# A change to a kernel

A Trainium2 kernel in Tile. Each change is traced through the code before it is run; then its result is given, and at the end why.

## The inputs

From the reference program:

~~~python
D_MODEL = 2048
BATCH = 1
SEQ = 256
DEPTH = 1
N_META = 16
POOL_WIDTH = 1024
POOL_GROUPS = 4
POOL_WINDOWS = (2, 4, 8, 16)
POOL_GC = POOL_WIDTH // POOL_GROUPS
CONV_WIDTH = 1024
CONV_K = 3
N_BRANCH = 2
IN_COLS = POOL_WIDTH + 3 * CONV_WIDTH + N_BRANCH * D_MODEL
PEER_HEADS = 8
PEER_QDIM = 256
PEER_HALF = PEER_QDIM // 2
N_KEYS = 128
N_EXPERTS = N_KEYS * N_KEYS
PEER_TOPK = 16
PEER_BLOCK = 128
DN_ALPHA = (2.0 * DEPTH) ** 0.25
DN_BETA = (8.0 * DEPTH) ** -0.25
LN_EPS = 1e-5
kernel_name = "hybrid_pool_shortconv_peer_deepnorm_block"
_drawn_inputs = setup_inputs
def setup_inputs(seed: int = 0) -> dict:
    key = jax.random.key(seed)
    ks = jax.random.split(key, 24)
    f32 = jnp.float32
    L = DEPTH
    def nrm(k, shape, scale):
        return jax.random.normal(k, shape, f32) * scale
    return {
        "x": nrm(ks[0], (BATCH, SEQ, D_MODEL), 1.0),
        "meta_tokens": nrm(ks[1], (N_META, D_MODEL), 1.0),
        "ln_in_g": 1.0 + nrm(ks[2], (D_MODEL,), 0.02),
        "ln_in_b": nrm(ks[3], (D_MODEL,), 0.02),
        "w_in": nrm(ks[4], (L, D_MODEL, IN_COLS), D_MODEL ** -0.5),
        "pool_w": nrm(ks[5], (L, POOL_GROUPS, POOL_GC, POOL_GC), POOL_GC ** -0.5),
        "pool_scale": 1.0 + nrm(ks[6], (L, POOL_WIDTH), 0.02),
        "pool_proj": nrm(ks[7], (L, POOL_WIDTH, D_MODEL), POOL_WIDTH ** -0.5),
        "conv_w": nrm(ks[8], (L, CONV_K, 1, CONV_WIDTH), CONV_K ** -0.5),
        "conv_b": nrm(ks[9], (L, CONV_WIDTH), 0.02),
        "conv_proj": nrm(ks[10], (L, CONV_WIDTH, D_MODEL), CONV_WIDTH ** -0.5),
        "w_out": nrm(ks[11], (L, D_MODEL, D_MODEL), DN_BETA * D_MODEL ** -0.5),
        "ln1_g": 1.0 + nrm(ks[12], (L, D_MODEL), 0.02),
        "ln1_b": nrm(ks[13], (L, D_MODEL), 0.02),
        "peer_wq": nrm(ks[14], (L, D_MODEL, PEER_HEADS * PEER_QDIM), D_MODEL ** -0.5),
        "peer_keys_1": nrm(ks[15], (L, PEER_HEADS, N_KEYS, PEER_HALF), PEER_HALF ** -0.5),
        "peer_keys_2": nrm(ks[16], (L, PEER_HEADS, N_KEYS, PEER_HALF), PEER_HALF ** -0.5),
        "expert_u": nrm(ks[17], (L, N_EXPERTS, D_MODEL), D_MODEL ** -0.5),
        "expert_v": nrm(ks[18], (L, N_EXPERTS, D_MODEL), DN_BETA * PEER_HEADS ** -0.5),
        "ln2_g": 1.0 + nrm(ks[19], (L, D_MODEL), 0.02),
        "ln2_b": nrm(ks[20], (L, D_MODEL), 0.02),
    }
def setup_inputs(seed=0):
    import zlib
    import numpy as np
    out = dict(_drawn_inputs(seed))
    spreads = {}
    factors = {'meta_tokens': 3.034,
     'pool_scale': 6.683,
     'conv_b': 6.623,
     'ln2_g': 8.5,
     'ln2_b': 8.361,
     'ln_in_b': 3.259}
    for name, (base, spread) in spreads.items():
        noise = np.random.default_rng([zlib.crc32(name.encode()), seed]).standard_normal(out[name].shape)
        drawn = base * np.exp(spread * noise) if base else spread * noise
        out[name] = __import__('jax').numpy.asarray(drawn.astype(out[name].dtype))
    for name, factor in factors.items():
        out[name] = (out[name] * factor).astype(out[name].dtype)
    return out
~~~

## The kernel

This version passes the check below. Lines that stand in the diff are not repeated here, as marked.

~~~python
from contextlib import ExitStack
import concourse.bass as bass
import concourse.tile as tile
from concourse import mybir
from concourse._compat import with_exitstack
from concourse.masks import make_identity
F32 = mybir.dt.float32
F32R = mybir.dt.float32r
I32 = mybir.dt.int32
U32 = mybir.dt.uint32
AF = mybir.ActivationFunctionType
OP = mybir.AluOpType
AX = mybir.AxisListType
PSUM = bass.MemoryType.PSUM
P = 128
D = 2048
KD = D // P
T = 256
NT = T // P
META = 16
TT = T + META
WINDOWS = (2, 4, 8, 16)
NCH = 8
HEADS = 8
TOPK = 16
NKEY = 128
NCT = 2 * HEADS
ALPHA = 2.0 ** 0.25
EPS = 1e-5
LOWEST = -3.4e38
SEG = [(0, 16), (1, 8), (2, 5), (3, 4), (4, 3), (5, 2), (6, 2), (7, 2)]
# ... lines 32 to 51 stand in the diff
        nc.scalar.copy(hi, full)
        lo_part(lo, full, hi)
    def load(src, shape=None):
# ... lines 55 to 61 stand in the diff
            nc.scalar.copy(hi, raw[:, s])
            lo_part(lo, raw[:, s], hi, lo_eng)
            yield hi, lo
    def mm3(ps, whi, wlo, xhi, xlo, first, last):
# ... lines 66 to 71 stand in the diff
    ident = const.tile([P, P], F32, name="ident")
# ... lines 73 to 80 stand in the diff
        nc.gpsimd.tensor_tensor(r[:n], r[:n], neghalf[:n], op=OP.pow)
        return r
    def stats(st, src, c, n):
        nc.vector.bn_stats(out=st[:n, c, :], in_=src)
    def st_tile():
        return const.tile([P, 4, 6], F32, name="st", bufs=4)
    def mean_rstd(st, n):
        mv = const.tile([P, 2], F32, name="mv", bufs=4)
        nc.vector.bn_aggr(out=mv[:n], in_=st[:n])
# ... lines 90 to 99 stand in the diff
            for c in range(2):
                nc.sync.dma_start(res[:, t, c * 1024:(c + 1) * 1024],
                                  x[t * P:(t + 1) * P, c * 1024:(c + 1) * 1024])
        nc.sync.dma_start(sm, small)
        scale_c = sm[:, 0:8]
        conv_w = sm[:, 8:32].rearrange("p (k c) -> p k c", k=3)
        conv_b = sm[:, 32:40]
        g_in = sm[:, 40:56]
        b_in = sm[:, 56:72]
        make_identity(nc, ident)
        nc.gpsimd.iota(iota, pattern=[[1, P]], base=0, channel_multiplier=0,
                       allow_small_or_imprecise_dtypes=True)
        nc.gpsimd.memset(neghalf, -0.5)
        for src, n, in ((mt[:META], META), (res[:, 0], P), (res[:, 1], P)):
            st = st_tile()
            for c in range(4):
                stats(st, src[:, c * 512:(c + 1) * 512], c, n)
            mv, r = mean_rstd(st, n)
            normalize(nc.vector, src, src, mv, r, n)
        h_hi = pers.tile([P, KD, TT], F32R, name="h_hi")
        h_lo = pers.tile([P, KD, TT], F32R, name="h_lo")
        for k in range(KD):
            ps = ps_mm()
            ks = slice(k * P, (k + 1) * P)
            nc.tensor.transpose(ps[:, 0:META], mt[:META, ks], ident[:META, :META])
            for t in range(NT):
                nc.tensor.transpose(ps[:, META + t * P:META + (t + 1) * P], res[:, t, ks], ident)
            ht = a2.tile([P, TT], F32, name="ht", bufs=2)
            nc.scalar.activation(ht, ps[:, :TT], AF.Identity, bias=b_in[:, k:k + 1], scale=g_in[:, k:k + 1])
            nc.vector.tensor_copy(h_hi[:, k], ht)
            lo_part(h_lo[:, k], ht, h_hi[:, k])
        lg = lnp.tile([P, D], F32, name="lng")
        lb = lnp.tile([P, D], F32, name="lnb")
        wi = [0]
        def in_tile(cols0):
            ps = ps_mm()
# ... lines 136 to 142 stand in the diff
                    mm3(ps[:, :n], hi[:, cs], lo[:, cs], h_hi[:, k, cols0:], h_lo[:, k, cols0:],
                        k == 0, k == KD - 1)
            return ps[:, :n]
        ya_hi = a1.tile([P, NCH, T], F32R, name="ya_hi")
        ya_lo = a1.tile([P, NCH, T], F32R, name="ya_lo")
        yb_hi = a1.tile([P, NCH, T], F32R, name="yb_hi")
        yb_lo = a1.tile([P, NCH, T], F32R, name="yb_lo")
        pooled = {}
        for g, w in enumerate(WINDOWS):
            a = a2.tile([P, 2, TT], F32, name="a")
            for j in range(2):
                nc.scalar.copy(a[:, j], in_tile(0))
            prev, width = a, 1
            while width < w:
                cur = a2.tile([P, 2, TT], F32, name="win", bufs=2)
                lo_t = 2 * width - 1
                nc.vector.tensor_tensor(cur[:, :, lo_t:], prev[:, :, lo_t:],
                                        prev[:, :, lo_t - width:TT - width], op=OP.add)
                prev, width = cur, 2 * width
            po = a2.tile([P, 2, T], F32, name="po", bufs=1)
            nc.vector.scalar_tensor_tensor(po, prev[:, :, META:], 1.0 / w, a[:, :, META:],
                                           op0=OP.mult, op1=OP.subtract)
            p_hi = a2.tile([P, 2, T], F32R, name="p_hi", bufs=2)
            p_lo = a2.tile([P, 2, T], F32R, name="p_lo", bufs=2)
            split(p_hi, p_lo, po)
            pooled[g] = (p_hi, p_lo)
            if g == 0:
                praw = load(pool_w, lambda t: t.rearrange("p a b -> p (a b)"))
                bcast_row(lg, lin_g)
                bcast_row(lb, lin_b)
                for t in range(NT):
                    nc.gpsimd.tensor_tensor(res[:, t], res[:, t], lg, op=OP.mult)
# ... lines 175 to 181 stand in the diff
                        ps = ps_mm()
                        for ck in range(2):
                            o = (gg % 2) * 512 + ck * 256 + dt * P
                            mm3(ps[:, :T], hi[:, o:o + P], lo[:, o:o + P],
                                pooled[gg][0][:, ck], pooled[gg][1][:, ck], ck == 0, ck == 1)
                        n = gg * 2 + dt
                        y = a2.tile([P, T], F32, name="y")
                        nc.vector.tensor_scalar(y, ps[:, :T], scale_c[:, n:n + 1], None, op0=OP.mult)
                        split(ya_hi[:, n], ya_lo[:, n], y)
        for c in range(NCH):
            zh = a2.tile([P, TT], F32, name="zh", bufs=1)
            nc.scalar.copy(zh, in_tile(0))
            z = a2.tile([P, TT], F32, name="z", bufs=1)
            nc.vector.tensor_tensor(z, in_tile(0), zh, op=OP.mult)
            cv = a2.tile([P, T], F32, name="cv", bufs=1)
            nc.vector.tensor_scalar(cv, z[:, META - 2:TT - 2], conv_w[:, 0, c:c + 1], conv_b[:, c:c + 1],
                                    op0=OP.mult, op1=OP.add)
            for k in (1, 2):
                nc.vector.scalar_tensor_tensor(cv, z[:, META - 2 + k:TT - 2 + k], conv_w[:, k, c:c + 1], cv,
# ... lines 201 to 208 stand in the diff
            nc.scalar.activation(g0, in_tile(META), AF.Sigmoid)
# ... lines 210 to 216 stand in the diff
                    mm3(ps[:, :T], hi[:, cs], lo[:, cs], xh[:, k], xl[:, k], k == 0, k == NCH - 1)
                pss.append(ps)
            nc.vector.tensor_tensor(g0, pss[0][:, :T], g0, op=OP.mult)
            nc.vector.tensor_tensor(g1, pss[1][:, :T], g1, op=OP.mult)
            nc.vector.tensor_tensor(g0, g0, g1, op=OP.add)
# ... lines 222 to 350 stand in the diff
            ps = ps_mm()
            for i in range(3):
                nc.tensor.transpose(ps[:, i * P:(i + 1) * P], ijf[:, i], ident)
# ... lines 354 to 395 stand in the diff
                    mm3(ps[:, :T], hi[:, cs], lo[:, cs], x_hi[:, k, :T], x_lo[:, k, :T], k == 0, k == KD - 1)
            gl = gelp.tile([P, T], F32, name="gl")
# ... lines 398 to 417 stand in the diff
                    for t in range(NT):
                        ts = slice(t * P, (t + 1) * P)
                        for st_, mv_, lab in ((c_hi, hi, 0), (c_hi, lo, 1), (c_lo, hi, 2)):
                            for c in range(2):
                                cs = slice(c * 512, (c + 1) * 512)
                                nc.tensor.matmul(pss[t][c], st_[:, ts], mv_[:, cs],
                                                 start=first and lab == 0, stop=last and lab == 2)
            for t in range(NT):
# ... lines 426 to 453 stand in the diff
        bcast_row(lb2, ln2_b)
        for t in range(NT):
            st = st_tile()
            for c in range(4):
                stats(st, res[:, t, c * 512:(c + 1) * 512], c, P)
# ... lines 459 to 469 stand in the diff
    from concourse.bass_utils import run_bass_kernel_spmd as run
    def c(a):
        return np.ascontiguousarray(a)
    i = {k: np.asarray(v) for k, v in inputs.items()}
    w = i["w_in"][0].reshape(KD, P, 64, P).transpose(2, 1, 0, 3)
    order = list(range(8))
    for n in range(8):
        order += [8 + n, 24 + n, 16 + n]
    for n in range(16):
        order += [32 + n, 48 + n]
    w = c(w[order]).reshape(64, P, D)
    small = c(np.concatenate([
        i["pool_scale"][0].reshape(8, P).T,
        i["conv_w"][0, :, 0].reshape(3 * 8, P).T,
        i["conv_b"][0].reshape(8, P).T,
        i["ln_in_g"].reshape(KD, P).T,
        i["ln_in_b"].reshape(KD, P).T,
    ], axis=1))
    pool_w = c(i["pool_w"][0].reshape(4, 2, P, 256).transpose(2, 0, 1, 3)).reshape(P, D)
    def by_m(a):
        return a.reshape(8, P, KD, P).transpose(2, 1, 0, 3)
    projs = c(np.stack([by_m(i["pool_proj"][0]), by_m(i["conv_proj"][0])], axis=2)).reshape(KD, P, D)
# ... lines 492 to 498 stand in the diff
        "projs": projs, "w_out": by_chunk(i["w_out"][0]), "wq": by_chunk(i["peer_wq"][0]), "keys": keys,
        "eu": eu, "ev": c(i["expert_v"][0]),
        "ln1_g": c(i["ln1_g"][0]), "ln1_b": c(i["ln1_b"][0]),
        "ln2_g": c(i["ln2_g"][0]), "ln2_b": c(i["ln2_b"][0]),
        "lin_g": c(i["ln_in_g"]), "lin_b": c(i["ln_in_b"]),
    }
    nc = bacc.Bacc("TRN2", target_bir_lowering=False, num_devices=1, dynamic_dma_scratch_size=1024)
    args = {n: nc.dram_tensor(f"in_{n}", a.shape, mybir.dt.from_np(a.dtype), kind="ExternalInput").ap()
            for n, a in arrays.items()}
    out = nc.dram_tensor("out_y", (T, D), F32, kind="ExternalOutput").ap()
    with tile.TileContext(nc) as tc:
        block(tc, out=out, **args)
    r = run(nc, [{f"in_{n}": a for n, a in arrays.items()}], core_ids=[0])
    return r.results[0]["out_y"].reshape(1, T, D)
~~~

## The check

Each version is built for the chip and then run in the instruction-level simulator with its race detector on. The run must end, and the outputs must be finite and agree with the reference within bounds. A version can fail by a data race, a semaphore race, a deadlock, NaN or inf, wrong values, a read of memory that it has not written, or a refusal by the build. The simulator fills memory that was never written with NaN and refuses most reads of bytes that still belong to an earlier tile. Tile gives a tile its slot at its first write; tiles of one tag take their slots in the order in which the code first writes them, while other ready work may be reordered; a deadlock over slots is found when the kernel is built.

## Change 1, to the kernel above

~~~diff
--- before.py
+++ after.py
@@ -32,20 +32,23 @@
 NCAND = 50
 NB = 4
 NBLK = NKEY // NB
-LEAD = 4
-HALF_I = NKEY // 2
+LEAD = 18
+PIECES = (16, 48, 16, 48)
 @with_exitstack
 def block(ctx, tc, x, meta, w_in, small, pool_w, projs, w_out, wq, keys, eu, ev,
           ln1_g, ln1_b, ln2_g, ln2_b, lin_g, lin_b, out):
     nc = tc.nc
-    const = ctx.enter_context(tc.tile_pool(name="const", bufs=1))
-    pers = ctx.enter_context(tc.tile_pool(name="pers", bufs=1))
-    raws = ctx.enter_context(tc.tile_pool(name="raws", bufs=3))
-    parts = ctx.enter_context(tc.tile_pool(name="parts", bufs=3))
+    def pool(stack, name, bufs, side="left"):
+        return stack.enter_context(tc.tile_pool(name=name, bufs=bufs, side=side, reuse_waits="tile"))
+    const = pool(ctx, "const", 1)
+    pers = pool(ctx, "pers", 1)
+    raws = pool(ctx, "raws", 3)
     mm = ctx.enter_context(tc.tile_pool(name="mm", bufs=4, space=PSUM))
     accp = ctx.enter_context(tc.tile_pool(name="accp", bufs=1, space=PSUM))
     def ps_mm():
         return mm.tile([P, 512], F32, name="mm")
+    def ps_acc(t, c):
+        return accp.tile([P, 512], F32, name=f"acc{t}{c}")
     def lo_part(lo, full, hi, eng=None):
         (eng or nc.vector).tensor_tensor(lo, full, hi.bitcast(F32), op=OP.subtract)
     def split(hi, lo, full):
@@ -55,7 +58,7 @@
         t = raws.tile([P, 2, 1024], F32, name="raw")
         nc.sync.dma_start(t if shape is None else shape(t), src)
         return t
-    def halves(raw, lo_eng=None):
+    def halves(parts, raw, lo_eng=None):
         for s in range(2):
             hi = parts.tile([P, 1024], F32R, name="whi")
             lo = parts.tile([P, 1024], F32R, name="wlo")
@@ -66,6 +69,10 @@
         nc.tensor.matmul(ps, whi, xhi, start=first, stop=False)
         nc.tensor.matmul(ps, whi, xlo, start=False, stop=False)
         nc.tensor.matmul(ps, wlo, xhi, start=False, stop=last)
+    def mm3x(ps, xhi, xlo, whi, wlo, first, last):
+        nc.tensor.matmul(ps, xhi, whi, start=first, stop=False)
+        nc.tensor.matmul(ps, xhi, wlo, start=False, stop=False)
+        nc.tensor.matmul(ps, xlo, whi, start=False, stop=last)
     def bcast_row(t, src):
         nc.sync.dma_start(t, bass.AP(tensor=src.tensor, offset=src.offset, ap=[[0, P], [1, D]]))
     res = pers.tile([P, NT, D], F32, name="res")
@@ -73,8 +80,10 @@
     iota = const.tile([P, P], F32, name="iota")
     neghalf = const.tile([P, 1], F32, name="neghalf")
     sm = const.tile([P, 72], F32, name="sm")
-    keys_hi = const.tile([P, NCT, NKEY], F32R, name="keys_hi")
-    keys_lo = const.tile([P, NCT, NKEY], F32R, name="keys_lo")
+    i_T = const.tile([P, T], F32, name="i_T")
+    j_T = const.tile([P, T], F32, name="j_T")
+    g_hiT = const.tile([P, T], F32, name="g_hiT")
+    g_loT = const.tile([P, T], F32, name="g_loT")
     def rstd_of(mv, n):
         r = const.tile([P, 1], F32, name="rstd", bufs=4)
         nc.vector.tensor_scalar(r[:n], mv[:n, 1:2], EPS, None, op0=OP.add)
@@ -90,10 +99,14 @@
         return mv, rstd_of(mv, n)
     def normalize(eng, dst, src, mv, r, n):
         eng.tensor_scalar(dst, src, mv[:n, 0:1], r[:n], op0=OP.subtract, op1=OP.mult)
+    p_ln = ExitStack()
+    lnp = pool(p_ln, "lnp", 1, "right")
+    p_m = ExitStack()
+    mp = pool(p_m, "mp", 1, "right")
     with ExitStack() as pa:
-        lnp = pa.enter_context(tc.tile_pool(name="lnp", bufs=1))
-        a1 = pa.enter_context(tc.tile_pool(name="a1", bufs=1))
-        a2 = pa.enter_context(tc.tile_pool(name="a2", bufs=1))
+        parts = pool(pa, "parts", 3)
+        a1 = pool(pa, "a1", 1)
+        a2 = pool(pa, "a2", 1)
         mt = lnp.tile([P, D], F32, name="lng")
         nc.sync.dma_start(mt[:META], meta)
         for t in range(NT):
@@ -136,7 +149,7 @@
             n = TT - cols0
             raw = load(w_in[wi[0]], lambda t: t.rearrange("p a b -> p (a b)"))
             wi[0] += 1
-            for s, (hi, lo) in enumerate(halves(raw)):
+            for s, (hi, lo) in enumerate(halves(parts, raw)):
                 for kk in range(8):
                     k = s * 8 + kk
                     cs = slice(kk * P, (kk + 1) * P)
@@ -175,7 +188,7 @@
                     nc.gpsimd.tensor_tensor(res[:, t], res[:, t], lb, op=OP.add)
             if g % 2 == 1:
                 if g == 1:
-                    pw = halves(praw)
+                    pw = halves(parts, praw)
                 hi, lo = next(pw)
                 for gg in (g - 1, g):
                     for dt in range(2):
@@ -201,8 +214,8 @@
                                                op0=OP.mult, op1=OP.add)
             nc.vector.tensor_tensor(cv, in_tile(META), cv, op=OP.mult)
             split(yb_hi[:, c], yb_lo[:, c], cv)
-        m_hi = a1.tile([P, KD, T], F32R, name="m_hi")
-        m_lo = a1.tile([P, KD, T], F32R, name="m_lo")
+        m_hi = mp.tile([P, KD, T], F32R, name="m_hi")
+        m_lo = mp.tile([P, KD, T], F32R, name="m_lo")
         for m in range(KD):
             praw = load(projs[m], lambda t: t.rearrange("p a b -> p (a b)"))
             g0 = a2.tile([P, T], F32, name="g0", bufs=2)
@@ -210,7 +223,7 @@
             g1 = a2.tile([P, T], F32, name="g1", bufs=2)
             nc.scalar.activation(g1, in_tile(META), AF.Sigmoid)
             pss = []
-            for (hi, lo), (xh, xl) in zip(halves(praw), ((ya_hi, ya_lo), (yb_hi, yb_lo))):
+            for (hi, lo), (xh, xl) in zip(halves(parts, praw), ((ya_hi, ya_lo), (yb_hi, yb_lo))):
                 ps = ps_mm()
                 for k in range(NCH):
                     cs = slice(k * P, (k + 1) * P)
@@ -222,129 +235,141 @@
             split(m_hi[:, m], m_lo[:, m], g0)
         bcast_row(lg, ln1_g)
         bcast_row(lb, ln1_b)
-        def row_major(weights, c, t, xh, xl, ps):
+    with ExitStack() as pw:
+        parts = pool(pw, "parts", 8 + 3)
+        def two_tiles(weights, xh, xl, lo_engs, done):
+            kept, ps = [], {}
+            def use(t, n):
+                c, s = divmod(n, 8)
+                if s == 0:
+                    ps[t] = ps_acc(t, c % 2)
+                hi, lo = kept[n]
+                ts = slice(t * P, (t + 1) * P)
+                for kk in range(2):
+                    k = s * 2 + kk
+                    cs = slice(kk * 512, (kk + 1) * 512)
+                    mm3x(ps[t], xh[:, k, ts], xl[:, k, ts], hi[:, cs], lo[:, cs], k == 0, k == KD - 1)
+                if s == 7:
+                    done(t, c, ps[t])
+            for n in range(32 + 8):
+                if n < 32:
+                    if n % 2 == 0:
+                        raw = load(weights[n // 8, n % 8 // 2], lambda v: v.rearrange("p a b -> p (a b)"))
+                        gen = halves(parts, raw, lo_engs(n))
+                    kept.append(next(gen))
+                    use(0, n)
+                if n >= 8:
+                    use(1, n - 8)
+        st1 = [st_tile(), st_tile()]
+        x_hi = pers.tile([P, KD, TT], F32R, name="h_hi")
+        x_lo = pers.tile([P, KD, TT], F32R, name="h_lo")
+        def out_done(t, c, ps):
+            cs = slice(c * 512, (c + 1) * 512)
+            nc.vector.scalar_tensor_tensor(res[:, t, cs], res[:, t, cs], ALPHA, ps, op0=OP.mult, op1=OP.add)
+            stats(st1[t], res[:, t, cs], c, P)
+            if c < 3:
+                return
+            mv, r = mean_rstd(st1[t], P)
+            ts = slice(t * P, (t + 1) * P)
             for q in range(4):
-                raw = load(weights[c, q], lambda v: v.rearrange("p a b -> p (a b)"))
-                for s, (hi, lo) in enumerate(halves(raw)):
-                    for kk in range(2):
-                        k = q * 4 + s * 2 + kk
-                        cs = slice(kk * 512, (kk + 1) * 512)
-                        ts = slice(t * P, (t + 1) * P)
-                        mm3x(ps, xh[:, k, ts], xl[:, k, ts], hi[:, cs], lo[:, cs], k == 0, k == KD - 1)
-        def mm3x(ps, xh, xl, hi, lo, first, last):
-            nc.tensor.matmul(ps, xh, hi, start=first, stop=False)
-            nc.tensor.matmul(ps, xh, lo, start=False, stop=False)
-            nc.tensor.matmul(ps, xl, hi, start=False, stop=last)
-        for t in range(NT):
-            st = st_tile()
-            for c in range(4):
-                ps = ps_mm()
-                row_major(w_out, c, t, m_hi, m_lo, ps)
-                cs = slice(c * 512, (c + 1) * 512)
-                nc.vector.scalar_tensor_tensor(res[:, t, cs], res[:, t, cs], ALPHA, ps, op0=OP.mult, op1=OP.add)
-                stats(st, res[:, t, cs], c, P)
-            mv, r = mean_rstd(st, P)
-            normalize(nc.vector, res[:, t], res[:, t], mv, r, P)
-            nc.vector.tensor_tensor(res[:, t], res[:, t], lg, op=OP.mult)
-            nc.vector.tensor_tensor(res[:, t], res[:, t], lb, op=OP.add)
-    x_hi = pers.tile([P, KD, TT], F32R, name="h_hi")
-    x_lo = pers.tile([P, KD, TT], F32R, name="h_lo")
-    pb = ctx.enter_context(tc.tile_pool(name="pb", bufs=1))
-    gelp = ctx.enter_context(tc.tile_pool(name="gelp", bufs=NB * LEAD + 2))
-    coefp = ctx.enter_context(tc.tile_pool(name="coefp", bufs=NB + 1))
-    ohp = ctx.enter_context(tc.tile_pool(name="ohp", bufs=2))
-    i_T = pb.tile([P, T], F32, name="i_T")
-    j_T = pb.tile([P, T], F32, name="j_T")
-    g_hiT = pb.tile([P, T], F32R, name="g_hiT")
-    g_loT = pb.tile([P, T], F32, name="g_loT")
-    with ExitStack() as pt:
-        tk = pt.enter_context(tc.tile_pool(name="tk", bufs=1))
-        tk2 = pt.enter_context(tc.tile_pool(name="tk2", bufs=2))
-        kraw = [load(keys[s], lambda v: v.rearrange("p a b -> p (a b)")[:, :1024]) for s in range(2)]
-        for s in range(2):
-            kh = keys_hi.rearrange("p a b -> p (a b)")[:, s * 1024:(s + 1) * 1024]
-            kl = keys_lo.rearrange("p a b -> p (a b)")[:, s * 1024:(s + 1) * 1024]
-            split(kh, kl, kraw[s][:, 0])
-        def to_xT(t):
-            for q in range(4):
+                cs = slice(q * 512, (q + 1) * 512)
+                nc.vector.scalar_tensor_tensor(res[:, t, cs], res[:, t, cs], mv[:, 0:1], lg[:, cs],
+                                               op0=OP.subtract, op1=OP.mult)
+                nc.vector.scalar_tensor_tensor(res[:, t, cs], res[:, t, cs], r, lb[:, cs],
+                                               op0=OP.mult, op1=OP.add)
                 ps = ps_mm()
                 for kk in range(4):
                     k = q * 4 + kk
                     nc.tensor.transpose(ps[:, kk * P:(kk + 1) * P], res[:, t, k * P:(k + 1) * P], ident)
                 p4 = ps.rearrange("p (a b) -> p a b", a=4)
-                ts = slice(t * P, (t + 1) * P)
                 split(x_hi[:, q * 4:q * 4 + 4, ts], x_lo[:, q * 4:q * 4 + 4, ts], p4)
-            nc.scalar.mul(res[:, t], res[:, t], ALPHA)
-        def scores(t):
-            s_sb = tk2.tile([P, NCT, NKEY], F32, name="s_sb")
-            for c in range(4):
-                ps = ps_mm()
-                row_major(wq, c, t, x_hi, x_lo, ps)
-                qs = tk2.tile([P, 512], F32, name="qs", bufs=1)
-                nc.scalar.copy(qs, ps)
-                pq = ps_mm()
-                for i in range(4):
-                    nc.tensor.transpose(pq[:, i * P:(i + 1) * P], qs[:, i * P:(i + 1) * P], ident)
-                q_hi = tk2.tile([P, 512], F32R, name="q_hi")
-                q_lo = tk2.tile([P, 512], F32R, name="q_lo")
-                split(q_hi, q_lo, pq)
-                pss = ps_mm()
-                for i in range(4):
-                    ct = c * 4 + i
-                    qc = slice(i * P, (i + 1) * P)
-                    mm3x(pss[:, qc], q_hi[:, qc], q_lo[:, qc], keys_hi[:, ct], keys_lo[:, ct], True, True)
-                nc.scalar.copy(s_sb[:, c * 4:(c + 1) * 4, :], pss.rearrange("p (a b) -> p a b", a=4))
-            return s_sb
+                nc.gpsimd.tensor_scalar(res[:, t, cs], res[:, t, cs], ALPHA, None, op0=OP.mult)
+        two_tiles(w_out, m_hi, m_lo, lambda n: nc.gpsimd if n % 4 == 1 else nc.vector, out_done)
+        p_m.close()
+        rt = pool(pw, "rt", 1, "right")
+        rt2 = pool(pw, "rt2", 2, "right")
         def top16(src, v, vi):
             nc.vector.max(out=v[:, 0:8], in_=src)
             nc.vector.max_index(out=vi[:, 0:8], in_max=v[:, 0:8], in_values=src)
             nc.vector.match_replace(out=src, in_to_replace=v[:, 0:8], in_values=src, imm_value=LOWEST)
             nc.vector.max(out=v[:, 8:16], in_=src)
             nc.vector.max_index(out=vi[:, 8:16], in_max=v[:, 8:16], in_values=src)
-        def route(t, s_sb):
-            v = tk.tile([P, NCT, TOPK], F32, name="v")
-            vi = tk.tile([P, NCT, TOPK], U32, name="vi")
-            for ct in range(NCT):
-                top16(s_sb[:, ct], v[:, ct], vi[:, ct])
-            vf = tk.tile([P, NCT, TOPK], F32, name="vf")
+        chunk_keys = {}
+        efs = [rt.tile([P, HEADS, TOPK], F32, name=f"ef{t}") for t in range(NT)]
+        tops = [rt.tile([P, HEADS, TOPK], F32, name=f"top{t}") for t in range(NT)]
+        def get_keys(c):
+            if c not in chunk_keys:
+                kr = rt2.tile([P, 4, NKEY], F32, name="kr")
+                nc.sync.dma_start(kr, keys[:, c])
+                kh = rt2.tile([P, 4, NKEY], F32R, name="kh")
+                kl = rt2.tile([P, 4, NKEY], F32R, name="kl")
+                split(kh, kl, kr)
+                chunk_keys[c] = (kh, kl)
+            return chunk_keys[c]
+        def q_done(t, c, ps):
+            kh, kl = get_keys(c)
+            qs = rt.tile([P, 512], F32, name="qs")
+            nc.scalar.copy(qs, ps)
+            pq = ps_mm()
+            for i in range(4):
+                nc.tensor.transpose(pq[:, i * P:(i + 1) * P], qs[:, i * P:(i + 1) * P], ident)
+            q_hi = rt2.tile([P, 512], F32R, name="q_hi")
+            q_lo = rt2.tile([P, 512], F32R, name="q_lo")
+            split(q_hi, q_lo, pq)
+            pss = ps_mm()
+            for i in range(4):
+                qc = slice(i * P, (i + 1) * P)
+                mm3x(pss[:, qc], q_hi[:, qc], q_lo[:, qc], kh[:, i], kl[:, i], True, True)
+            s_sb = rt2.tile([P, 4, NKEY], F32, name="s_sb")
+            nc.scalar.copy(s_sb, pss.rearrange("p (a b) -> p a b", a=4))
+            v = rt2.tile([P, 4, TOPK], F32, name="v")
+            vi = rt2.tile([P, 4, TOPK], U32, name="vi")
+            for i in range(4):
+                top16(s_sb[:, i], v[:, i], vi[:, i])
+            vf = rt2.tile([P, 4, TOPK], F32, name="vf")
             nc.vector.tensor_copy(vf, vi)
             vv = v.rearrange("p (h s) k -> p s h k", s=2)
             ff = vf.rearrange("p (h s) k -> p s h k", s=2)
             nc.vector.tensor_scalar(ff[:, 0], ff[:, 0], float(NKEY), None, op0=OP.mult)
-            cs = tk.tile([P, HEADS, NCAND], F32, name="cs")
-            ci = tk.tile([P, HEADS, NCAND], F32, name="ci")
-            for dst, s in ((cs, vv), (ci, ff)):
+            cs = rt2.tile([P, 2, NCAND], F32, name="cs")
+            ci = rt2.tile([P, 2, NCAND], F32, name="ci")
+            for dst, s, eng in ((cs, vv, nc.vector), (ci, ff, nc.gpsimd)):
                 o = 0
                 for a, n in SEG:
-                    nc.vector.tensor_tensor(dst[:, :, o:o + n], s[:, 0, :, a:a + 1].to_broadcast([P, HEADS, n]),
-                                            s[:, 1, :, 0:n], op=OP.add)
+                    eng.tensor_tensor(dst[:, :, o:o + n], s[:, 0, :, a:a + 1].to_broadcast([P, 2, n]),
+                                      s[:, 1, :, 0:n], op=OP.add)
                     o += n
-                nc.vector.tensor_tensor(dst[:, :, o:o + 8], s[:, 0, :, 8:16],
-                                        s[:, 1, :, 0:1].to_broadcast([P, HEADS, 8]), op=OP.add)
-            top = tk.tile([P, HEADS, TOPK], F32, name="top")
-            pos = tk.tile([P, HEADS, TOPK], U32, name="pos")
-            for h in range(HEADS):
+                eng.tensor_tensor(dst[:, :, o:o + 8], s[:, 0, :, 8:16],
+                                  s[:, 1, :, 0:1].to_broadcast([P, 2, 8]), op=OP.add)
+            hs = slice(2 * c, 2 * c + 2)
+            top = tops[t][:, hs]
+            pos = rt2.tile([P, 2, TOPK], U32, name="pos")
+            for h in range(2):
                 top16(cs[:, h], top[:, h], pos[:, h])
-            posf = tk.tile([P, HEADS, TOPK], F32, name="posf")
+            posf = rt2.tile([P, 2, TOPK], F32, name="posf")
             nc.vector.tensor_copy(posf, pos)
-            shape = [P, HEADS, TOPK, NCAND]
-            eq = tk.tile(shape, F32, name="eq")
+            shape = [P, 2, TOPK, NCAND]
+            eq = rt.tile(shape, F32, name="eq")
             nc.vector.tensor_tensor(eq, iota[:, None, None, :NCAND].to_broadcast(shape),
                                     posf[:, :, :, None].to_broadcast(shape), op=OP.is_equal)
             nc.vector.tensor_tensor(eq, eq, ci[:, :, None, :].to_broadcast(shape), op=OP.mult)
-            ef = tk.tile([P, HEADS * TOPK], F32, name="ef")
-            nc.vector.tensor_reduce(out=ef, in_=eq.rearrange("p h k c -> p (h k) c"), axis=AX.X, op=OP.add)
-            ei = tk.tile([P, HEADS * TOPK], I32, name="ei")
-            nc.vector.tensor_copy(ei, ef)
-            ij = tk.tile([P, 2, HEADS * TOPK], I32, name="ij")
+            nc.vector.tensor_reduce(out=efs[t][:, hs].rearrange("p h k -> p (h k)"),
+                                    in_=eq.rearrange("p h k c -> p (h k) c"), axis=AX.X, op=OP.add)
+            if c == 3:
+                finish(t)
+        def finish(t):
+            top = tops[t]
+            ei = rt.tile([P, HEADS * TOPK], I32, name="ei")
+            nc.vector.tensor_copy(ei, efs[t].rearrange("p h k -> p (h k)"))
+            ij = rt.tile([P, 2, HEADS * TOPK], I32, name="ij")
             nc.vector.tensor_scalar(ij[:, 0], ei, 7, None, op0=OP.arith_shift_right)
             nc.vector.tensor_scalar(ij[:, 1], ei, NKEY - 1, None, op0=OP.bitwise_and)
-            ijf = tk.tile([P, 3, HEADS * TOPK], F32, name="ijf")
+            ijf = rt.tile([P, 3, HEADS * TOPK], F32, name="ijf")
             nc.vector.tensor_copy(ijf[:, 0:2], ij)
             gt = ijf[:, 2].rearrange("p (h k) -> p h k", h=HEADS)
             nc.vector.tensor_tensor(gt, top, top[:, :, 0:1].to_broadcast([P, HEADS, TOPK]), op=OP.subtract)
             nc.scalar.activation(gt, gt, AF.Exp)
-            sums = tk.tile([P, HEADS, 1], F32, name="sums")
+            sums = rt.tile([P, HEADS, 1], F32, name="sums")
             nc.vector.tensor_reduce(out=sums, in_=gt, axis=AX.X, op=OP.add)
             nc.vector.reciprocal(sums, sums)
             nc.vector.tensor_tensor(gt, gt, sums.to_broadcast([P, HEADS, TOPK]), op=OP.mult)
@@ -354,42 +379,43 @@
             ts = slice(t * P, (t + 1) * P)
             nc.scalar.copy(i_T[:, ts], ps[:, 0:P])
             nc.scalar.copy(j_T[:, ts], ps[:, P:2 * P])
-            nc.scalar.copy(g_hiT[:, ts], ps[:, 2 * P:3 * P])
-            lo_part(g_loT[:, ts], ps[:, 2 * P:3 * P], g_hiT[:, ts])
-        to_xT(0)
-        s0 = scores(0)
-        to_xT(1)
-        route(0, s0)
-        s1 = scores(1)
-        route(1, s1)
-    with ExitStack() as pgs:
-        pg = pgs.enter_context(tc.tile_pool(name="pg", bufs=1))
-        def gates(hf, G):
-            for tg in range(T // 8):
+            nc.scalar.copy(g_hiT[:, ts].bitcast(F32R), ps[:, 2 * P:3 * P])
+            nc.vector.tensor_tensor(g_loT[:, ts], ps[:, 2 * P:3 * P], g_hiT[:, ts], op=OP.subtract)
+        two_tiles(wq, x_hi, x_lo, lambda n: nc.gpsimd, q_done)
+    p_ln.close()
+    with ExitStack() as pb:
+        parts = pool(pb, "parts", 3)
+        gelp = pool(pb, "gelp", LEAD + 2)
+        ohp = pool(pb, "ohp", 2)
+        coefp = pool(pb, "coefp", NB + 1)
+        pg = pool(pb, "pg", 1)
+        GT = 8
+        rmax = max(PIECES)
+        def gates(i0, rows, G):
+            for t0 in range(0, T, GT):
+                A = ohp.tile([P, GT, rmax], F32, name="A")
+                Ah = ohp.tile([P, GT, rmax], F32R, name="Ah")
+                Al = ohp.tile([P, GT, rmax], F32R, name="Al")
+                shape = [P, GT, rows]
+                nc.vector.tensor_tensor(A[:, :, :rows], iota[:, None, i0:i0 + rows].to_broadcast(shape),
+                                        i_T[:, t0:t0 + GT, None].to_broadcast(shape), op=OP.is_equal)
+                for dst, g in ((Ah, g_hiT), (Al, g_loT)):
+                    nc.vector.tensor_tensor(dst[:, :, :rows], A[:, :, :rows],
+                                            g[:, t0:t0 + GT, None].to_broadcast(shape), op=OP.mult)
                 ps = ps_mm()
-                for s in range(2):
-                    t0 = tg * 8 + s * 4
-                    A = ohp.tile([P, 4, HALF_I], F32R, name="A")
-                    Bh = ohp.tile([P, 4, P], F32R, name="Bh")
-                    Bl = ohp.tile([P, 4, P], F32R, name="Bl")
-                    shape = [P, 4, HALF_I]
-                    nc.vector.tensor_tensor(A, iota[:, None, hf * HALF_I:(hf + 1) * HALF_I].to_broadcast(shape),
-                                            i_T[:, t0:t0 + 4, None].to_broadcast(shape), op=OP.is_equal)
-                    for u in range(4):
-                        tt = t0 + u
-                        for B, gT in ((Bh, g_hiT.bitcast(F32)), (Bl, g_loT)):
-                            nc.vector.tensor_scalar(B[:, u], iota, j_T[:, tt:tt + 1], gT[:, tt:tt + 1],
-                                                    op0=OP.is_equal, op1=OP.mult)
-                        o = ps[:, (s * 4 + u) * HALF_I:(s * 4 + u + 1) * HALF_I]
-                        nc.tensor.matmul(o, Bh[:, u], A[:, u], start=True, stop=False)
-                        nc.tensor.matmul(o, Bl[:, u], A[:, u], start=False, stop=True)
-                nc.scalar.copy(G[:, :, tg * 8:(tg + 1) * 8],
-                               ps.rearrange("p (t i) -> p i t", t=8))
+                for u in range(GT):
+                    if u % 4 == 0:
+                        B = ohp.tile([P, 4, P], F32R, name="B")
+                    nc.vector.tensor_scalar(B[:, u % 4], iota, j_T[:, t0 + u:t0 + u + 1], None, op0=OP.is_equal)
+                    o = ps[:, u * rows:(u + 1) * rows]
+                    nc.tensor.matmul(o, B[:, u % 4], Ah[:, u, :rows], start=True, stop=False)
+                    nc.tensor.matmul(o, B[:, u % 4], Al[:, u, :rows], start=False, stop=True)
+                nc.scalar.copy(G[:, :, t0:t0 + GT], ps[:, :GT * rows].rearrange("p (t i) -> p i t", t=GT))
         gels = {}
         def up(e, lo_eng):
             raw = load(eu[e], lambda t: t.rearrange("p a b -> p (a b)"))
             ps = ps_mm()
-            for s, (hi, lo) in enumerate(halves(raw, lo_eng)):
+            for s, (hi, lo) in enumerate(halves(parts, raw, lo_eng)):
                 for kk in range(8):
                     k = s * 8 + kk
                     cs = slice(kk * P, (kk + 1) * P)
@@ -398,20 +424,21 @@
             nc.scalar.activation(gl, ps[:, :T], AF.Gelu)
             gels[e] = gl
         coefs = {}
-        def coef(e, G):
+        def coef(e):
             gl = gels.pop(e)
-            nc.vector.tensor_tensor(gl, gl, G[:, e % HALF_I, :], op=OP.mult)
+            G, r, _ = G_of[e]
+            nc.vector.tensor_tensor(gl, gl, G[:, r, :], op=OP.mult)
             c_hi = coefp.tile([P, T], F32R, name="c_hi")
             c_lo = coefp.tile([P, T], F32R, name="c_lo")
             split(c_hi, c_lo, gl)
             coefs[e] = (c_hi, c_lo)
         def down(b, dh):
             es = range(b * NB, (b + 1) * NB)
-            pss = [[accp.tile([P, 512], F32, name=f"acc{t}{c}") for c in range(2)] for t in range(NT)]
+            pss = [[ps_acc(t, c) for c in range(2)] for t in range(NT)]
             for e0 in range(b * NB, (b + 1) * NB, 2):
                 src = ev[e0 * P:(e0 + 2) * P, dh * 1024:(dh + 1) * 1024].rearrange("(e p) d -> p e d", p=P)
                 raw = load(src)
-                for s, (hi, lo) in enumerate(halves(raw)):
+                for s, (hi, lo) in enumerate(halves(parts, raw)):
                     e = e0 + s
                     c_hi, c_lo = coefs[e]
                     first, last = e == es[0], e == es[-1]
@@ -426,28 +453,31 @@
                 for c in range(2):
                     cs = slice(dh * 1024 + c * 512, dh * 1024 + (c + 1) * 512)
                     nc.vector.tensor_tensor(res[:, t, cs], res[:, t, cs], pss[t][c], op=OP.add)
-        Gs = {}
-        n_up = 0
-        for b in range(LEAD):
+        G_of = {}
+        def piece(n):
+            if n < len(PIECES):
+                i0, rows = sum(PIECES[:n]), PIECES[n]
+                G = pg.tile([P, rows, T], F32, name=f"G{n % 2}")
+                gates(i0, rows, G)
+                for r in range(rows):
+                    G_of[i0 + r] = (G, r, n if r == 0 else None)
+        for e in range(LEAD):
+            up(e, nc.gpsimd)
+        piece(0)
+        n_up = LEAD
+        for b in range(NBLK):
             for e in range(b * NB, (b + 1) * NB):
-                up(e, nc.gpsimd)
-        Gs[0] = pg.tile([P, HALF_I, T], F32, name="G")
-        gates(0, Gs[0])
-        for b in range(NBLK):
-            if b * NB == HALF_I:
-                Gs[1] = pg.tile([P, HALF_I, T], F32, name="G")
-                gates(1, Gs[1])
-            for e in range(b * NB, (b + 1) * NB):
-                coef(e, Gs[e // HALF_I])
-            ups = [e for e in range((b + LEAD) * NB, (b + LEAD + 1) * NB) if e < NKEY]
-            for e in ups[:NB // 2]:
-                up(e, None)
-            down(b, 0)
-            for e in ups[NB // 2:]:
-                up(e, None)
-            down(b, 1)
+                if G_of[e][2] is not None:
+                    piece(G_of[e][2] + 1)
+                coef(e)
+            for dh in range(2):
+                for _ in range(NB // 2):
+                    if n_up < NKEY:
+                        up(n_up, None)
+                        n_up += 1
+                down(b, dh)
     with ExitStack() as pf:
-        lnq = pf.enter_context(tc.tile_pool(name="lnq", bufs=1))
+        lnq = pool(pf, "lnq", 1)
         lg2 = lnq.tile([P, D], F32, name="lg2")
         lb2 = lnq.tile([P, D], F32, name="lb2")
         bcast_row(lg2, ln2_g)
@@ -459,11 +489,15 @@
             mv, r = mean_rstd(st, P)
             for c in range(4):
                 cs = slice(c * 512, (c + 1) * 512)
-                eng = nc.gpsimd if c == 3 else nc.vector
-                normalize(eng, res[:, t, cs], res[:, t, cs], mv, r, P)
-                eng.tensor_tensor(res[:, t, cs], res[:, t, cs], lg2[:, cs], op=OP.mult)
-                eng.tensor_tensor(res[:, t, cs], res[:, t, cs], lb2[:, cs], op=OP.add)
-                nc.sync.dma_start(out[t * P:(t + 1) * P, cs], res[:, t, cs])
+                o = res[:, t, cs]
+                if c == 3:
+                    normalize(nc.gpsimd, o, o, mv, r, P)
+                    nc.gpsimd.tensor_tensor(o, o, lg2[:, cs], op=OP.mult)
+                    nc.gpsimd.tensor_tensor(o, o, lb2[:, cs], op=OP.add)
+                else:
+                    nc.vector.scalar_tensor_tensor(o, o, mv[:, 0:1], lg2[:, cs], op0=OP.subtract, op1=OP.mult)
+                    nc.vector.scalar_tensor_tensor(o, o, r, lb2[:, cs], op0=OP.mult, op1=OP.add)
+                nc.sync.dma_start(out[t * P:(t + 1) * P, cs], o)
 def kernel(**inputs):
     import numpy as np
     import concourse.bacc as bacc
@@ -492,7 +526,7 @@
     def by_chunk(a):
         return c(a.reshape(4, 4, P, 4, 512).transpose(3, 0, 2, 1, 4)).reshape(4, 4, P, D)
     keys = np.stack([i["peer_keys_1"][0], i["peer_keys_2"][0]], axis=1)
-    keys = c(keys.reshape(2, 8, NKEY, P).transpose(0, 3, 1, 2)).reshape(2, P, 1024)
+    keys = c(keys.reshape(4, 4, NKEY, P).transpose(3, 0, 1, 2))
     eu = c(i["expert_u"][0].reshape(NKEY, P, KD, P).transpose(0, 3, 2, 1)).reshape(NKEY, P, D)
     arrays = {
         "x": c(i["x"][0]), "meta": c(i["meta_tokens"]), "w_in": w, "small": small, "pool_w": pool_w,
~~~

### Trace

1. The diff in order.
 - `LEAD` 4 to 18, now counted in experts; `PIECES` replaces `HALF_I`.
 - A `pool` helper adds sides; `const`, `pers`, `raws` are left pools; `ps_acc` names the four accumulator banks; `parts` leaves the outer scope.
 - `halves` takes `parts`; `mm3x` moves up.
 - `keys_hi`/`keys_lo` leave `const`; `i_T`, `j_T`, `g_hiT`, `g_loT` enter it.
 - `lnp` and `mp` become right pools; `m_hi`/`m_lo` move to `mp`.
 - `two_tiles` with `parts` of 11 replaces `row_major`; `out_done` fuses norm, transpose and ALPHA.
 - `rt`, `rt2`, `q_done`, `finish` replace the `tk` routing.
 - Gates come in pieces of 16, 48, 16, 48 rows, tags `G0`/`G1`.
 - `coef`, `down`, the main loop and the final norm are reworded; the host lays keys out as [P, 4, 4, 128].

2. PSUM. Does it still hold eight banks? `mm` has 4 buffers of [P, 512] F32, 2 KiB each, and `acc00`, `acc01`, `acc10`, `acc11` one each: 4 + 4 = 8. `two_tiles` uses `ps_acc(t, c % 2)`, the same four tags as `down`. At t=0, c=2 the tag `acc00` was last read by `done(0, 0)`, already issued. A gate piece fills at most 8 * 48 = 384 of 512 columns. This closes.

3. Slots of `whi`/`wlo` in `two_tiles`. Trip n=0 keeps part 0. At n=8 part 8 is written and `use(0, 8)` runs, then `use(1, 0)` frees part 0, so nine parts are live. At n=31 part 31 comes in and `use(1, 23)` runs; trips 32 to 39 drain 24 to 31. Eleven slots cover nine live parts, and the order of writes never needs a slot whose last reader is written later. `raws` with 3 buffers frees a raw after its second half. No cycle here.

4. Keys per chunk. `get_keys(c)` writes `kr`, `kh`, `kl` with two slots. `done(0, c)` comes at n = 8c+7 and `done(1, c)` at n = 8c+15, the same trip in which `done(0, c+1)` comes first. So chunk c+1 is created while c is still due: two live. Chunk c+2 comes at 8c+23, after c's last read. Host: index 4c+i of (half, head) pairs interleaved, since the stack on axis 1 gives [8, 2, ...], reshaped to [4, 4]; `keys[:, c]` is [P, 4, 128]. Source and destination shapes match.

5. Space in the `pa` scope. Base left: `const` is ident 512, iota 512, neghalf 32, sm 288, four [P, 256] tiles 4096, rstd 128, st 384, mv 128: 6080 bytes. `pers` is res 16384 plus two of 16*272*4 = 17408: 51200. `raws` is 3 * 8192 = 24576. Base: 81856. To it come `parts` 24576, `a1` 32768, `a2` about 27264, `lnp` 16384, `mp` 32768: about 215616 bytes. Below 229376 (224 KiB).

6. Space in the `pw` scope, first half. `parts = pool(pw, "parts", 8 + 3)` has two tags of 4096 bytes, 11 slots each: 90112. Base 81856 + 90112 = 171968; `lnp` 16384 gives 188352; `mp` 32768 gives 221120. `dynamic_dma_scratch_size=1024` takes 1 KiB where the usual carveout takes 16 KiB, so at most 228352 bytes stand open if only that is taken. This half fits.

7. Space in the `pw` scope, second half. `p_m.close()` gives back 32768 bytes on the right, and `rt`, `rt2` open there while `parts` and `lnp` stay open (`p_ln.close()` comes after `two_tiles(wq, ...)`). Do they fit?
 - `rt`, one buffer: ef0, ef1 1024; top0, top1 1024; qs 2048; eq 2*16*50*4 = 6400; ei 512; ij 1024; ijf 1536; sums 32. Sum 13600.
 - `rt2`, two buffers: kr, kh, kl, q_hi, q_lo, s_sb 6 * 2048 = 12288; v, vi, vf 768; cs, ci 400 each, padded 416, 832; pos, posf 256. Sum 14144, twice 28288.
 - Total 188352 + 13600 + 28288 = 230240 bytes.
 The Trainium skill's SBUF page gives 224 KiB active per partition, 229376 bytes, before any scratch. The sum is 864 bytes over that, and 1888 over with the 1 KiB scratch.

8. Is the excess an effect of the padding? Removing every pad to 32 bytes saves 64 for cs and ci, 28 for neghalf, 112 for rstd, 96 for mv: 300. The sum is then 229940, still above 229376. Could one of the counted pools be closed by then? `const`, `pers`, `raws` live on `ctx`; `parts`, `rt`, `rt2` on `pw`; `lnp` on `p_ln`. All are open at once. The tags `h_hi`/`h_lo` are counted once, because `x_hi`/`x_lo` reuse them. As a cross-check on the method, the earlier code's routing scope adds up to 18368 + 51200 + 24576 + 24576 + 4096 + 18432 + 10240 + 10240 + 26624 + 37024 = 225376, which fits under 228352 and agrees with a version that builds. So the excess stands.

9. Remaining places. In `pb`: base 81856, `parts` 24576, `gelp` 20 * 1024 = 20480, `ohp` 2 * (3*1536 + 2048) = 13312, `coefp` 10240, `pg` 16384 + 49152: 216000, which fits. `gels`: 18 are live, four popped, then two and two added; 20 slots suffice. `piece(2)` is called at e=16, after `coef(0..15)` read `G0`; `piece(3)` at e=64, after the rows 16 to 63 of `G1`. The gate value now sits on A and the one-hot on B, the same product. The gpsimd instructions take SBUF only. The fused norm computes (x - mean)*g, then *r + b, the same value; `lg`/`lb` are loaded with the ln1 rows before.

10. Weighing. Order, slots, banks and values hold in the printed lines. The routing scope needs 230240 bytes per partition, more than the physical 229376, on every schedule and before anything runs. The forecast is a refusal for lack of SBUF space when `rt`/`rt2` are placed; the doubt left is how the builder sizes pools, since the margin is small.

Verdict before the run: the build refuses it (chance of passing: 10 in 100).

### Result

The version was refused by the build.

~~~text
ValueError: Not enough space for pool "rt2" with 27.625 kb per partition, max_allocated=0 in MemoryType.SB. There was 25.625 kb per partition left
  Pool allocated at kernel.py:42
  line 544, in kernel: block(tc, out=out, **args)
~~~

## Trying a fix

Step 7 found this fault: `rt2` needs its 28288 bytes, the message's 27.625 kb, and only 25.625 kb, 26240 bytes, is left, so 2048 are missing. `parts` holds eleven slots for the nine live parts of step 3; one slot fewer frees 8192 bytes.

~~~diff
--- before.py
+++ after.py
@@ -237,5 +237,5 @@
         bcast_row(lb, ln1_b)
     with ExitStack() as pw:
-        parts = pool(pw, "parts", 8 + 3)
+        parts = pool(pw, "parts", 8 + 2)
         def two_tiles(weights, xh, xl, lo_engs, done):
             kept, ps = [], {}
~~~

Ten slots of `whi` and `wlo` take 81920 bytes, so 34432 are open for the 28288 of `rt2`, with 6144 to spare. Part n + 1 is written after `use(1, n - 8)`, so nine are live at most and no slot cycle arises. Both double buffers of `rt2` stay. The `pa` and `pb` scopes are untouched and fit by the trace's sums. What is left is a fault that the early refusal hid, in scheduling or in values. Chance of passing: 83 in 100.

The patched version passed the check.

The run confirms that the patched version builds and gives right values in the simulator; it was not run on a chip. The patch cures the fault: `rt2` now has room. The code's order is unchanged, but the first write of a part now waits for the last use of the part ten before it, not eleven. It gives up one spare slot each of `whi` and `wlo`, so some room for preparing weights ahead. By the count of nine live parts, `8 + 1` would also do (not run).

## Why change 1 failed

The rule comes from the message: a pool whose slots exceed what is left per partition when it is placed is refused. Every pool open at that moment counts. `p_m.close()` has given back `mp`, but `p_ln.close()` comes only after `two_tiles(wq, ...)`. Before the change `parts` had three slots per tag, 24576 bytes, and the routing scope fitted.

No program exists after the refusal.

The trace in hindsight. The forecast before the first run was right, and step 7 decided it: its sum for `rt2` is the size that the message gives.

The message settles the doubt of step 10 about how pools are sized: tags times slots, with padding. Step 7 puts the excess at 864 bytes over the physical size and 1888 with the scratch; the builder's shortage is 2048. The count before `rt2`, 201952, plus 26240 left gives 228192, which is 160 below the 228352 of step 6; the printed lines do not say what holds those 160. The old scope's 225376 fits under either figure. Step 6's limit rested on a stated condition about the scratch.

The trace named no second fault, and the run of the patched version showed none. Step 3's count of nine live parts holds and is what allowed the repair.

To carry over. When a change adds slots or tiles to a pool, opens a new pool or keeps one open longer, add up in bytes every pool still open when each new pool opens, tags times slots with padding, not only at the start of the scope.
